# A change to a kernel

A Trainium2 kernel in raw Bass. Each change is traced through the code before it is run; then its result is given, and at the end why.

## The inputs

From the reference program:

~~~python
D_MODEL = 1024
BATCH = 1
SEQ = 512
DEPTH = 1
DEC_BATCH = 8
DEC_SEQ = 8
PAST_LEN = 2048
PAGE_SIZE = 128
SSM_WIDTH = D_MODEL // 2
SSM_GROUP = 16
SSM_GROUPS = SSM_WIDTH // SSM_GROUP
SSM_STATE = 64
DT_MIN = 0.001
DT_MAX = 0.1
SWA_HEADS = 8
SWA_KV_HEADS = 2
SWA_REP = SWA_HEADS // SWA_KV_HEADS
SWA_HEAD_DIM = 64
SWA_WIDTH = SWA_HEADS * SWA_HEAD_DIM
SWA_KV_WIDTH = SWA_KV_HEADS * SWA_HEAD_DIM
WINDOW = 128
REL_BUCKETS = 32
REL_MAX_DIST = 128
MEM_TOKENS = 256
MEM_HEADS = 4
MEM_HEAD_DIM = 128
MEM_WIDTH = MEM_HEADS * MEM_HEAD_DIM
N_BRANCHES = 3
IN_SPLITS = (SSM_WIDTH, SWA_WIDTH, SWA_KV_WIDTH, SWA_KV_WIDTH, MEM_WIDTH)
IN_COLS = sum(IN_SPLITS) + N_BRANCHES * D_MODEL
N_EXPERT_GROUPS = 4
EXPERTS_PER_GROUP = 8
N_EXPERTS = N_EXPERT_GROUPS * EXPERTS_PER_GROUP
TOP_K_IN_GROUP = 2
D_EXPERT = D_MODEL // 4
EPS = 1e-6
NEG_INF = -1e30
kernel_name = 'hybrid_s5_swa_sink_memx_hmoe_step'
~~~

The reference program's inputs, by name, type and shape:

~~~text
x_prompt: float32 [1, 512, 1024]
x_sample: float32 [8, 8, 1024]
cache_swa_k: float32 [1, 8, 128, 2, 64]
cache_swa_v: float32 [1, 8, 128, 2, 64]
state_ssm_re: float32 [1, 8, 32, 64]
state_ssm_im: float32 [1, 8, 32, 64]
cache_mem_k: float32 [1, 8, 256, 4, 128]
cache_mem_v: float32 [1, 8, 256, 4, 128]
mem_prompt: float32 [1, 256, 1024]
norm1_g: float32 [1, 1024]
w_in: float32 [1, 1024, 4864]
lam_re: float32 [1, 32, 64]
lam_im: float32 [1, 32, 64]
log_dt: float32 [1, 32]
bm_re: float32 [1, 32, 64, 16]
bm_im: float32 [1, 32, 64, 16]
cm_re: float32 [1, 32, 16, 64]
cm_im: float32 [1, 32, 16, 64]
d_skip: float32 [1, 512]
w_glu: float32 [1, 512, 512]
b_glu: float32 [1, 512]
sinks: float32 [1, 8]
rel_table: float32 [32, 8]
mem_norm_g: float32 [1, 1024]
w_mem_kv: float32 [1, 1024, 1024]
w_br_ssm: float32 [1, 512, 1024]
w_br_swa: float32 [1, 512, 1024]
w_br_mem: float32 [1, 512, 1024]
w_out: float32 [1, 1024, 1024]
norm2_g: float32 [1, 1024]
w_rg: float32 [1, 1024, 4]
b_rg: float32 [1, 4]
w_rexp: float32 [1, 1024, 32]
b_rexp: float32 [1, 32]
w_e_gate: float32 [1, 32, 1024, 256]
w_e_up: float32 [1, 32, 1024, 256]
w_e_down: float32 [1, 32, 256, 1024]
final_norm_g: float32 [1024]
~~~

## The kernel

This version passes the check below. Parts that the changes do not touch are left out, as marked.

~~~python
from contextlib import ExitStack
import concourse.bass as bass
from concourse import mybir
F32 = mybir.dt.float32
F32R = mybir.dt.float32r
U32 = mybir.dt.uint32
I32 = mybir.dt.int32
ALU = mybir.AluOpType
ACT = mybir.ActivationFunctionType
AX = mybir.AxisListType.X
P = 128
D = 1024
KT = D // P
NP_, NB, NQ = 512, 8, 8
T = NP_ + NB * NQ
TT = 5
ROWS = [128, 128, 128, 128, 64]
WROWS, WTOK = [64, 128, 128, 128, 128], [512, 0, 128, 256, 384]
TH = T // 2
G, CH, ST = 32, 16, 64
# ... lines 21 to 26 left out
NE, DE = 32, 256
PAIRS = 2 * T
RB = 64
OVER = 20
BLK = NE + OVER
NPAIR, NPAIR_ALL = NE // 2, BLK // 2
NOROW = 4096
WB = 2048
NBLOCKS = 35
# ... lines 36 to 38 left out
MAGIC = 12582912.0
O_W = 0
O_X = 8192
# ... lines 42 to 45 left out
H_AT = [O_H + (t + 1) % TT * D for t in range(TT)]
# ... lines 47 to 51 left out
O_ID = 31328
# ... lines 53 to 55 left out
O_A = 34336
# ... lines 57 to 68 left out
A_S = A_TAIL
# ... lines 70 to 80 left out
A_WG = [O_W + 2048, O_W + 4096, O_A + 4096, O_A + 6144, O_A + 10240]
# ... lines 82 to 129 left out
def piece_of(n, i):
    for off, dims, first, many in SLOTS_E[n % NSLOT]:
        if first <= 512 * i < first + many:
            if dims[-1][1] < 512:
                return off, dims
            rest = 512 * i - first
# ... lines 136 to 140 left out
def plan_chunks():
    chunks = []
    for first, end in ((0, NPAIR), (NPAIR, NPAIR_ALL)):
        for i in range(first, end):
            parts = [[("gu", i, h, x) for x in range(2)] for h in range(2)]
            if i > first:
# ... lines 147 to 151 left out
CHUNK_AT = {name: n for n, name in enumerate(CHUNKS)}
N_MAIN = 6 * NPAIR
# ... lines 154 to 164 left out
R_SIDE = R_TM + 192
R_SEL = [O_X + 4096 + 128 * t for t in range(4)] + [R_SIDE]
assert R_SIDE + 512 <= O_A
R_NB, R_RA, R_OB, R_FL, R_OV = _take(96), _take(10), _take(10), _take(10), _take(10)
R_W0, R_W1, R_SS = _take(TT), _take(TT), _take(16)
R_RH = _take(256)
# ... lines 171 to 183 stand in the diff
assert 10 * OVER <= 40 * TT
assert _at[0] <= O_H and R_MK + 64 * TT <= O_RS
def plan_jobs():
# ... lines 187 to 209 left out
    return {j: i for i, j in enumerate(jobs)}
# ... lines 211 to 216 left out
FILL = [2, 1, 1, 1, 1, 1, 1, 1, 1, 1, 2, 1, 4, 4, 4, 4]
def pieces_at(step):
    first = sum(FILL[:step])
    return PIECES[first:first + FILL[step]] if step < len(FILL) else PIECES[first:]
# ... lines 221 to 225 left out
BRANCH_BLOCKS = []
# ... lines 227 to 230 left out
def block_index(block):
    if block[0] == "w":
        return NBLOCKS - 4 + block[1]
    return NBLOCKS - 4 - len(BRANCH_BLOCKS) + BRANCH_BLOCKS.index(block)
def last_piece(block):
    return [q for q in PIECES if piece_block(q) == block][-1]
def is_high_only(b):
    first = NBLOCKS - 4 - len(BRANCH_BLOCKS)
    return first <= b < NBLOCKS - 4 and BRANCH_BLOCKS[b - first][0] == "h"
# ... lines 240 to 247 left out
SAMPLE = [n for n, unit in enumerate(UNITS) if unit[0] in ("ws", "ms")]
SWA = [n for n, unit in enumerate(UNITS) if unit[0] in ("w", "ws")]
J = plan_jobs()
def build(nc, small, ssm, h0, xT, x, memT, mem, wstream, wexp, bias, sbias, skT, sv, mkT, mv, cache_k, cache_v,
# ... lines 252 to 256 left out
    y_d = nc.dram_tensor("expert_rows", [PAIRS, D], F32)
# ... lines 258 to 264 left out
    with ExitStack() as ctx:
# ... lines 266 to 274 left out
        def at(off, *dims, p0=0, pn=P):
            return view(sb, off, dims, p0, pn)
        def r32(off, n):
            return view(sr, off, ((1, n),))
        def pat(i, off, *dims, p0=0, pn=P):
            return bass.AP(ps[i], p0 * 1024 + off, [[1024, pn]] + [[s, n] for s, n in dims])
        ident = at(O_ID, (1, 128))
# ... lines 282 to 290 left out
        ld_row = [sem(f"ld_row{t}") for t in range(TT)]
        squares, consts_set, gx_ready, xn_ready = sem("squares"), sem("consts_set"), sem("gx_ready"), sem("xn_ready")
# ... lines 293 to 320 left out
        xt_ps, xT_sb, gu_ps, th_ready, hid_ready, hT_ps, hT_sb, y_ps, y_copied = (
            sem(n) for n in ("xt_ps", "xT_sb", "gu_ps", "th_ready", "hid_ready", "hT_ps", "hT_sb", "y_ps", "y_copied"))
        rootf, y_sum, y_done, y_st = (sem(n) for n in ("rootf", "y_sum", "y_done", "y_st"))
        more_ps, diag_w = sem("more_ps"), sem("diag_w")
        cleared, slot_oh, slot_ps, y_half, y_hi, y_lo = (sem(n) for n in (
            "cleared", "slot_oh", "slot_ps", "y_half", "y_hi", "y_lo"))
# ... lines 327 to 331 left out
        def filled(eng, job):
            eng.wait_ge(ps_ready, J[job] + 1)
        def free_count(job):
            return J[job] // 4 + 1
        def wait_pos(eng, sem_, count):
            if count > 0:
                eng.wait_ge(sem_, count)
        def gate_slot(j):
            return O_UG + j * T if j < EARLY else O_PW + (j % 3) * T
# ... lines 341 to 346 stand in the diff
            def do(self, ins, to=None, value=None):
                to = self.step if to is None else to
                ins.then_inc(to, 1)
                self.count[id(to)] = self.count.get(id(to), 0) + 1
                self.last = (to, self.count[id(to)] if value is None else value)
            def free(self, ins, job):
                self.do(ins, ps_free[pair(job)], free_count(job))
            def settle(self):
                self.eng.wait_ge(*self.last)
        @block.sync
        def _(sp):
# ... lines 358 to 365 left out
            for t in range(TT):
                R = ROWS[t]
                sp.dma_start(at(A_XR[t], (1, D), pn=R), x[t * 128:t * 128 + R, :]).then_inc(ld_row[t], 16)
            sp.dma_start(at(A_XR[4], (1, D), p0=64, pn=64), x[512:576, :]).then_inc(ld_row[4], 16)
# ... lines 370 to 382 left out
            def chunk(n, e):
                kind, i, h, x = CHUNKS[n]
                o = 4096 if kind == "d" else 2048 * h
                for off, dims, first, many in SLOTS_E[n % NSLOT]:
                    src = wexp[e, :, o + first:o + first + many]
# ... lines 388 to 421 left out
                chunk(n, 2 * CHUNKS[n][1] + CHUNKS[n][3])
            def load_gain():
# ... lines 424 to 442 stand in the diff
                    e = sp.value_load(at(M_IDX + 64 + j, (1, 1), pn=1).bitcast(I32), min_val=0, max_val=NE - 1)
                    sp.wait_ge(ew_used, n + 1 - NSLOT)
                    chunk(n, e)
                sp.wait_ge(xt_ps, NPAIR_ALL)
                load_gain()
# ... lines 448 to 451 left out
            for n, t in enumerate(ORDER):
                R = WROWS[t]
                sp.wait_ge(y_done, n + 1)
                sp.dma_start(out_y[WTOK[t]:WTOK[t] + R, :], at(H_AT[t], (1, D), pn=R)).then_inc(y_st, 16)
            sp.wait_ge(y_st, 16 * TT)
        @block.tensor
        def _(pe):
# ... lines 459 to 462 left out
            def weights():
# ... lines 464 to 473 left out
            def mm(*a, **kw):
                return signed(nc.tensor.matmul(*a, **kw))
            def three(out, w_hi, w_lo, x_hi, x_lo, start, stop, n=TH, steps=None):
                hi, lo = ((n, 1), (n, 1)) if steps is None else ((s, 2) for s in steps)
                x_hi, x_lo = view(sr, x_hi, (hi, (1, n))), view(sr, x_lo, (lo, (1, n)))
                mm(out, r32(w_hi, 128), x_hi, start=start, stop=False)
                mm(out, r32(w_hi, 128), x_lo, start=False, stop=False)
                return mm(out, r32(w_lo, 128), x_hi, start=False, stop=stop)
            def turn_tile(*a):
                return signed(nc.tensor.transpose(*a))
# ... lines 484 to 498 left out
            def split_block(jobs, between=None):
                b = blocks_taken[0]
                w = weights()
                pe.wait_ge(lo_ready, LOWS.index(b) + 1)
                for i, job in enumerate(jobs):
# ... lines 504 to 507 left out
            def rows_of(job, off, w, wn, n, src, t, kts=KT, wstep=None, srcw=T):
                wstep = wn if wstep is None else wstep
                R = ROWS[t]
                for kt in range(kts):
                    last = mm(pat(pair(job), off, (1, n), pn=R), at(src + kt * srcw + t * 128, (1, R)),
                              at(w + kt * wstep, (1, n)), start=(kt == 0), stop=(kt == kts - 1))
                return last
# ... lines 515 to 538 left out
            for t in range(4):
                rows_of(f"u{t}", 256, wu[1], 256, 256, O_XG, t).then_inc(ps_ready, 1)
# ... lines 541 to 551 left out
            for t in range(TT - 1):
                take(f"kv{t}")
                rows_of(f"kv{t}", 0, w, 256, 256, O_XG, t).then_inc(ps_ready, 1)
# ... lines 555 to 565 left out
            pe.wait_ge(lo_ready, LOWS.index(XS[-1]) + 1)
# ... lines 567 to 626 left out
            for i in range(4):
                w = weights()
                take(f"mm{i}")
                pe.wait_ge(lo_ready, LOWS.index(f"mm{i}") + 1)
# ... lines 631 to 741 left out
            def rotate(n):
                pe.wait_ge(sel_ready, SAMPLE.index(n) + 1)
# ... lines 744 to 755 left out
            def piece(name):
# ... lines 757 to 762 left out
                if kind != "c":
                    pe.wait_ge(lo_ready, LOWS.index(blk) + 1)
# ... lines 765 to 775 left out
                else:
                    if name == "p0":
                        pe.wait_ge(lo_ready, LOWS.index("os") + 1)
                    if name == "p8":
                        pe.wait_ge(lo_ready, LOWS.index("om") + 1)
# ... lines 781 to 856 left out
            for b in range(4):
                job = f"w{b}1"
                take(job)
                pe.wait_ge(lo_ready, LOWS.index(("w", b)) + 1)
# ... lines 861 to 921 left out
            def turn_rows(i):
                pe.wait_ge(xg_ready[i % 2], 16 * ((i + 1) // 2))
                wait_pos(pe, xT_sb, i)
                for kt in range(KT):
                    last = turn_tile(pat(0, kt * 128, (1, 128)), at(M_XG + (i % 2) * 1024 + kt * 128, (1, 128)), ident)
                last.then_inc(xt_ps, 1)
# ... lines 928 to 945 left out
            def turn_hidden(i):
                pe.wait_ge(hid_ready, i + 1)
                wait_pos(pe, hT_sb, i)
                for c in range(2):
                    last = turn_tile(pat(2, c * 128, (1, 128)), at(M_HID + c * 128, (1, 128)), ident)
                last.then_inc(hT_ps, 1)
            def down(i):
# ... lines 953 to 955 left out
                for half in range(2):
# ... lines 957 to 961 left out
                    if i == NPAIR - 1 and half == 0:
                        last.then_inc(y_half, 1)
# ... lines 964 to 972 stand in the diff
                    R = WROWS[t]
# ... lines 974 to 979 stand in the diff
                    down(i - 1)
                gate_up(i, 0)
                if last:
                    own_rows(2)
                elif not first:
                    turn_hidden(i - 1)
                if i == NPAIR - 3:
# ... lines 987 to 992 left out
                if not first:
# ... lines 994 to 997 left out
            def pairs(i0, i1):
                if i0:
                    turn_rows(i0)
                for i in range(i0, i1):
# ... lines 1002 to 1043 stand in the diff
            with pe.If(many > 0):
                owed[:] = left
                own_rows(2, start=False)
                pe.wait_ge(oh2_ready, 1)
                for x in range(2):
                    for n in range(10):
                        R = WROWS[n % TT]
                        last = mm(pat(2, 512, (1, OVER // 2), p0=RB * x, pn=RB), at(R_TM + n * RB, (1, RB), pn=R),
                                  at(R_BV + n * OVER + x, (2, OVER // 2), pn=R), start=(n == 0), stop=(n == 9))
                last.then_inc(rows_ps, 1)
# ... lines 1054 to 1060 stand in the diff
            c = Chain(act, act_step)
            fn = nc.scalar.activation
            act.dma_start(at(O_SM + S_IN, (1, N_SMALL)), small).then_inc(ld["small"], 16)
# ... lines 1064 to 1067 left out
            act.dma_start(at(O_ID, (1, 128)), const[:, 0:128]).then_inc(ld["const"], 16)
# ... lines 1069 to 1074 left out
            for t in range(TT):
                R = ROWS[t]
                act.wait_ge(ld_row[t], 16 if t < TT - 1 else 32)
# ... lines 1078 to 1096 left out
            def high_x(part):
                dst, src, n = X_PARTS[part]
                fn(r32(dst, n), at(O_X + src, (1, n)), ACT.Copy).then_inc(hi_ready, 1)
            def early_high(b):
                act.wait_ge(w_ready[b % RING], 16 * loads_to(b))
                fn(r32(EARLY_HI[b], WB), at(raw_at(b), (1, WB)), ACT.Copy).then_inc(hi_ready, 1)
# ... lines 1103 to 1129 left out
            act.dma_start(y_d[:, :].rearrange("(p a) (h c) -> p (a h) c", p=P, c=512),
                          at(A_ZERO, (0, 2 * PAIRS // P), (1, 512))).then_inc(cleared, 16)
# ... lines 1132 to 1178 left out
            def high_weights(block):
# ... lines 1180 to 1183 left out
                fn(r32(high_at(block), 2048), at(raw_at(b), (1, WB)), ACT.Copy).then_inc(hi_ready, 1)
            def high_memory(i):
                b = MEM_BLOCK + i
                act.wait_ge(w_ready[b % RING], 16 * loads_to(b))
                fn(r32(A_MMH[i], WB), at(raw_at(b), (1, WB)), ACT.Copy).then_inc(hi_ready, 1)
            early_gate(1)
            act.wait_ge(memn, 1)
            fn(r32(A_MKH, 2048), at(A_MK, (1, 2048)), ACT.Copy).then_inc(hi_ready, 1)
# ... lines 1192 to 1307 left out
            def high(dst, src, n):
                fn(r32(dst, n), at(src, (1, n)), ACT.Copy).then_inc(hi_ready, 1)
            def high_sum(d):
                act.wait_ge(gate_used, 9 + d)
                for tiles in SUM_PARTS:
# ... lines 1313 to 1315 left out
                    else:
                        first, second = (sum_at(t, d, 1) for t in tiles)
# ... lines 1318 to 1377 left out
            def copy_x2T(t):
                R = WROWS[t]
# ... lines 1380 to 1387 left out
            for t in range(TT):
                R = WROWS[t]
# ... lines 1390 to 1400 left out
                fn(at(M_X2 + spare * 1024, (1, D), pn=R), at(H_AT[t], (1, D), pn=R), ACT.Square, accum_out=ss).then_inc(squares, 1)
# ... lines 1402 to 1405 left out
            last = at(M_X2, (1, D), pn=WROWS[4])
            fn(last, last, ACT.Copy, scale=at(R_SS + 4, (1, 1), pn=WROWS[4])).then_inc(x2_ready, 1)
# ... lines 1408 to 1410 left out
            def rows_turned(i):
                act.wait_ge(xt_ps, i + 1)
# ... lines 1413 to 1433 left out
            pairs(0, NPAIR)
            act.wait_ge(slot_oh, 3)
            act.wait_ge(y_sent[1], 16 * (NPAIR // 2 - 1))
            for half in range(2):
                act.wait_ge(*((y_ps, NPAIR) if half else (y_half, 1)))
                fn(r32(L_HI + half * 512, 512), pat(3, half * 512, (1, 512)), ACT.Copy, scale=at(L_W, (1, 1))).then_inc(y_hi, 1)
            with act.If(overflow(act) > 0):
                pairs(NPAIR, NPAIR_ALL)
            fn(at(R_SS + 15, (1, 1)), at(O_EPS, (1, 1)), ACT.Sqrt)
# ... lines 1443 to 1450 stand in the diff
        @block.vector
        def _(dve):
            c = Chain(dve, vec_step)
            v = nc.vector
            def sm(k, n=32, p0=0, pn=P):
                return at(O_SM + S_T + 32 * k, (1, n), p0=p0, pn=pn)
            def op(ins, settle=True):
                c.do(ins)
                if settle:
                    c.settle()
# ... lines 1461 to 1475 left out
            op(v.tensor_scalar(sm(8), sm(7), 1.0 / 6.283185307179586, MAGIC, ALU.mult, ALU.add))
            op(v.tensor_scalar(sm(8), sm(8), MAGIC, None, ALU.subtract))
# ... lines 1478 to 1486 left out
            for t in range(TT):
                R = ROWS[t]
                op(v.tensor_scalar(at(O_DG + t * 128, (1, R), pn=R), at(O_ID, (1, R), pn=R), at(O_RS + t, (1, 1), pn=R), None,
# ... lines 1490 to 1500 left out
            for j in range(2, 9):
# ... lines 1502 to 1506 left out
                op(v.tensor_tensor(pw(pr, j), sm(7), sm(8), ALU.subtract), False)
# ... lines 1508 to 1511 left out
            op(v.tensor_scalar(sm(9), pw(pr, 1), 1.0, None, ALU.subtract))
# ... lines 1513 to 1536 left out
            def low_x(part):
                hi, src, n = X_PARTS[part]
                dve.wait_ge(hi_ready, HIGHS.index(f"x{part}") + 1)
                v.tensor_tensor(r32(O_X + src, n), at(O_X + src, (1, n)), r32(hi, n).bitcast(F32), ALU.subtract).then_inc(lo_ready, 1)
            def early_low(b):
                dve.wait_ge(hi_ready, HIGHS.index(b) + 1)
                v.tensor_tensor(r32(raw_at(b), WB), at(raw_at(b), (1, WB)), r32(EARLY_HI[b], WB).bitcast(F32),
                                ALU.subtract).then_inc(lo_ready, 1)
# ... lines 1545 to 1645 left out
            for have in (1, 2, 4):
                top = (have - 1) * G
                many = (32, have), (1, G)
# ... lines 1649 to 1668 left out
            def carry(k, n):
                many = (224, n), (32, 7), (1, G)
                ends = (8 * G, n), (0, 7), (1, G)
                first = A_S + (8 * k - 1) * G
# ... lines 1673 to 1717 left out
            def low_memory(what, src, hi):
                dve.wait_ge(hi_ready, HIGHS.index(what) + 1)
                v.tensor_tensor(r32(src, 2048), at(src, (1, 2048)), r32(hi, 2048).bitcast(F32), ALU.subtract).then_inc(lo_ready, 1)
# ... lines 1721 to 1783 left out
            def divide(n):
                kind, a, b = UNITS[n]
                if kind in ("w", "ws"):
                    dve.wait_ge(exp_ready, SWA.index(n) + 1)
# ... lines 1788 to 1837 left out
            def low(what, src, hi, n):
                k = HIGHS.index(what) + 1
                dve.wait_ge(hi_ready, k)
                v.tensor_tensor(r32(src, n), at(src, (1, n)), r32(hi, n).bitcast(F32), ALU.subtract).then_inc(lo_ready, 1)
            def low_weights(block):
                low(block, raw_at(block_index(block)), high_at(block), WB)
            def low_sum(d):
                for k, tiles in enumerate(SUM_PARTS):
                    src = O_TH + d * T + WTOK[tiles[0]]
                    dve.wait_ge(hi_ready, HIGHS.index(("m", d, k)) + 1)
# ... lines 1848 to 1852 left out
                    v.tensor_tensor(lo, x, hi.bitcast(F32), ALU.subtract).then_inc(lo_ready, 1)
# ... lines 1854 to 1929 left out
            def choose(t):
# ... lines 1931 to 1946 left out
                if R < P:
# ... lines 1948 to 1959 left out
            def place_rows(t):
                R, mk = WROWS[t], R_MK + 32 * t
# ... lines 1962 to 1968 left out
            def select_first(t):
                R, mk, sel, tmp = WROWS[t], R_MK + 32 * t, R_SEL[t], R_SIDE + 128
# ... lines 1971 to 1977 left out
            def first_turned():
# ... lines 1979 to 1987 left out
                dve.sem_inc(xt_ps, 1)
                dve.sem_inc(xT_sb, 1)
            def add_table(t):
                filled(dve, f"tb{t}")
                tb, part = at(R_TB, (1, 32)), pat(pair(f"tb{t}"), 0, (1, 32))
                if t == 0:
                    c.free(v.tensor_scalar(tb, part, -1.0, float(NOROW), ALU.mult, ALU.add), f"tb{t}")
                elif t < TT - 1:
                    c.free(v.scalar_tensor_tensor(tb, part, -1.0, tb, ALU.mult, ALU.add), f"tb{t}")
                else:
                    c.free(v.scalar_tensor_tensor(at(M_IDX, (32, 2), (1, NPAIR)).bitcast(U32), pat(pair(f"tb{t}"), 0, (16, 2), (1, 16)),
                                                  -1.0, at(R_TB, (16, 2), (1, 16)), ALU.mult, ALU.add), f"tb{t}")
                c.settle()
# ... lines 2001 to 2009 stand in the diff
            c.do(v.tensor_tensor(at(M_WR, (40, KT), (1, 40)), at(M_WR, (40, KT), (1, 40)), at(M_GT, (1, KT), (0, 40)),
                                 ALU.mult), wr_ready)
# ... lines 2012 to 2042 left out
            op(v.tensor_tensor(at(R_GE, (4, n5), (1, 4)), at(R_LG, (40, n5), (1, 4)), at(R_GM, (8, n5), (0, 4)), ALU.subtract), False)
            c.do(v.tensor_tensor(at(R_ED, (1, n5)), at(R_EM + 1, (8, n5)), at(R_EM, (8, n5)), ALU.subtract), gate_d)
            c.settle()
            def whole(dst, src, n, less):
                op(v.tensor_scalar(at(dst, (1, n)), at(src, (1, n)), 1.0 / RB, -(less + RB / 2 - 0.5) / RB, ALU.mult, ALU.add))
                op(v.tensor_scalar(at(dst, (1, n)), at(dst, (1, n)), MAGIC, None, ALU.add))
                op(v.tensor_scalar(at(dst, (1, n)), at(dst, (1, n)), MAGIC, None, ALU.subtract))
# ... lines 2050 to 2052 left out
            op(v.tensor_tensor(at(ovo, (1, 32)), at(inc, (1, 32)), at(nb, (1, 32)), ALU.subtract))
            op(v.tensor_tensor(at(R_TM, (32, OVER), (1, 32)), at(inc, (0, OVER), (1, 32)), at(R_IOTA, (1, OVER), (0, 32)), ALU.is_le))
            op(v.tensor_reduce(at(R_TM, (1, OVER)), at(R_TM, (32, OVER), (1, 32)), AX, ALU.add))
            op(v.tensor_scalar(at(R_TM, (1, OVER)), at(R_TM, (1, OVER)), float(NE - 1), None, ALU.min))
# ... lines 2057 to 2059 left out
            op(v.tensor_reduce(at(R_W0, (1, n5)), at(R_GE, (4, n5), (1, 4)), AX, ALU.add), False)
            op(v.tensor_scalar(at(R_W1, (1, n5)), at(R_ED, (1, n5)), 1.0, None, ALU.add))
            op(v.tensor_tensor(at(R_W0, (1, n5)), at(R_W0, (1, n5)), at(R_W1, (1, n5)), ALU.mult))
            op(v.reciprocal(at(R_W0, (1, n5)), at(R_W0, (1, n5))))
            op(v.tensor_scalar(at(R_W0, (1, n5)), at(R_W0, (1, n5)), 0.5, None, ALU.mult))
            op(v.tensor_tensor(at(R_W1, (1, n5)), at(R_W0, (1, n5)), at(R_ED, (1, n5)), ALU.mult))
# ... lines 2066 to 2072 left out
                v.tensor_tensor(hid, th, u, ALU.mult).then_inc(hid_ready, 1)
            def result(i):
                dve.wait_ge(y_ps, i + 1)
# ... lines 2076 to 2083 stand in the diff
                mkw = L_TMP
                for k, w in enumerate((R_W0, R_W1)):
                    op(v.tensor_tensor(at(mkw + 10 * k, (2, TT), (1, 2)), at(R_MK + 32 * n5 * k + NE - 2, (32, TT), (1, 2)),
                                       at(w, (1, TT), (0, 2)), ALU.mult), k == 1)
                for t in range(TT):
                    R = WROWS[t]
                    for k, dst in enumerate((L_ONE, L_OH[t])):
# ... lines 2091 to 2093 left out
                    op(v.tensor_tensor(at(L_OH[t], (1, 128), pn=R), at(L_OH[t], (1, 128), pn=R), at(L_ONE, (1, 128), pn=R), ALU.add))
                dve.sem_inc(slot_oh, 1)
            def pick_slots():
# ... lines 2097 to 2102 stand in the diff
                dve.wait_ge(xt_ps, NPAIR)
                c.do(v.tensor_tensor(view(sr, L_SEL, ((RB, 10), (1, RB))), at(R_IOTA, (0, 10), (1, RB)),
                                     at(L_TMP, (1, 10), (0, RB)), ALU.is_equal), slot_oh, 3)
            def pairs(i0, i1):
                for i in range(i0, i1 - 1):
# ... lines 2108 to 2110 left out
                    if i == NPAIR - 4:
                        weight_diagonals()
                        weigh_slots()
                    if i == NPAIR - 2:
# ... lines 2115 to 2124 stand in the diff
                dve.wait_ge(opened, list(SEEDED).index(t) + 1)
                c.do(v.scalar_tensor_tensor(pat(PICKED[t], 0, (1, D), pn=R), at(A_WG[t] + D, (1, D), pn=R),
                                            at(R_W1 + t, (1, 1), pn=R), at(A_WG[t], (1, D), pn=R), ALU.mult, ALU.add), seeded)
            def low_rows(half):
                dve.wait_ge(y_hi, half + 1)
# ... lines 2130 to 2137 stand in the diff
            with dve.If(overflow(dve) > 0):
                dve.wait_ge(y_lo, 2)
                result(NPAIR - 1)
# ... lines 2141 to 2144 left out
                op(v.tensor_scalar(ov, fl, 1.0, None, ALU.is_ge), False)
                op(v.scalar_tensor_tensor(ob, fl, -1.0, ob, ALU.add, ALU.add), False)
                op(v.scalar_tensor_tensor(ra, fl, -float(RB), ra, ALU.mult, ALU.add))
# ... lines 2148 to 2155 left out
                numbers(R_TB, NPAIR, OVER // 2)
                pairs(NPAIR, NPAIR_ALL)
                result(NPAIR_ALL - 1)
                dve.wait_ge(y_sent[1], 16 * (NPAIR_ALL // 2))
                for dst, n in ((L_HI, 1024), (L_LO, 1024), (L_SEL, 640)):
# ... lines 2161 to 2194 stand in the diff
        def _(pool):
            stores = [0]
            def store(dst, src):
# ... lines 2198 to 2228 left out
            pool.dma_start(at(A_MV, (D, 2), (1, D)), mem.rearrange("(t p) d -> p t d", p=P)).then_inc(ld["mem"], 16)
# ... lines 2230 to 2247 left out
            for a in range(2):
                for part, src in enumerate((mkT, mv)):
                    if part or a:
                        filled(pool, f"{'S' if part else 'O'}{UNITS.index(('ms', a if part else a - 1, 0))}")
                    for b4 in range(4):
                        pool.dma_start(at(A_MK + b4 * 1024, (1, 1024)), src[4 * a + b4]).then_inc(ld_kv[b4], 16)
            for t in range(TT):
                R = WROWS[t]
                if t == TT - 2:
                    pool.wait_ge(lo_ready, LOWS.index(("m", 4, 2)) + 1)
                    pool.dma_start(at(M_WR, (1, 368)), wr).then_inc(ld["wr"], 16)
                    pool.dma_start(at(M_G2, (1, D)), bass.AP(rows.tensor, rows.offset, [[0, P], [1, D]])).then_inc(ld["rows"], 16)
                    pool.dma_start(at(R_TRI, (1, N_CONST - 128)), const[:, 128:N_CONST]).then_inc(ld["rows"], 16)
                filled(pool, "p7" if t < TT - 2 else "p15")
                if t == TT - 1:
                    pool.wait_ge(lo_ready, LOWS.index(("m", 7, 2)) + 1)
                pool.dma_start(at(H_AT[t], (1, D), pn=R), x[WTOK[t]:WTOK[t] + R, :])\
                    .then_inc(ld_kv[t] if t < TT - 1 else ld_x4, 16)
            for t in range(TT):
                R = WROWS[t]
                if t == TT - 1:
# ... lines 2269 to 2271 left out
                    nc.gpsimd.tensor_tensor(at(M_X2, (1, D), pn=R), at(H_AT[t], (1, D), pn=R), at(M_G2, (1, D), pn=R),
                                            ALU.mult).then_inc(x2_gain, 1)
                pool.wait_ge(x2_ready, t + 1)
                pool.dma_start(x2_d[WTOK[t]:WTOK[t] + R, :], at(M_X2 + (t % 2) * 1024, (1, D), pn=R)).then_inc(x2_out[t % 2], 16)
# ... lines 2276 to 2278 left out
            def gather(i):
                wait_pos(pool, xt_ps, i - 1)
# ... lines 2281 to 2284 left out
            def scatter(i):
# ... lines 2286 to 2288 left out
                pool.indirect_dma_start(
                    out=y_d[:, :], out_offset=bass.IndirectOffsetOnAxis(at(M_IDX + i, (1, 1)).bitcast(U32), 0),
# ... lines 2291 to 2300 left out
                        scatter(i - 1)
            pairs(0, NPAIR)
            for s in range(2):
# ... lines 2304 to 2310 stand in the diff
                pairs(NPAIR, NPAIR_ALL)
                scatter(NPAIR_ALL - 1)
                for s in range(2):
                    pool.wait_ge(y_sent[s], 16 * (NPAIR_ALL // 2))
            pool.wait_ge(out_st, 16 * stores[0])
def columns_block(w, cols):
    w = w[:, cols]
    return w.reshape(-1, P, w.shape[1]).transpose(1, 0, 2).reshape(P, -1)
def kernel(**inputs):
# ... lines 2320 to 2324 left out
    cat, tile = np.concatenate, np.tile
    def dup(v):
        return cat([v.T, v.T])
    order = [4 * kv + 2 * pair_ + side for kv in range(2) for side in range(2) for pair_ in range(2)]
    small = cat([
        dup(a["lam_re"][0]), dup(a["lam_im"][0]), tile(a["log_dt"][0], (P, 1)),
        a["norm1_g"][0].reshape(KT, P).T, a["mem_norm_g"][0].reshape(KT, P).T, a["b_glu"][0].reshape(4, P).T,
        tile(a["d_skip"][0].reshape(G, CH).T, (8, 1)), tile(a["sinks"][0][order], (P, 1)),
        tile(np.repeat(a["sinks"][0].reshape(2, 4).T, NQ, axis=0), (4, 1))], axis=1)
    bm_re, bm_im = (a[n][0].transpose(1, 0, 2).reshape(ST, -1) for n in ("bm_re", "bm_im"))
    cm_re, cm_im = (a[n][0].transpose(2, 0, 1).reshape(ST, -1) for n in ("cm_re", "cm_im"))
    ssm = cat([cat([m, m]) for m in (bm_re, bm_im, cm_re, cm_im)], axis=1)
    s_re, s_im = (a[n][0].transpose(2, 0, 1).reshape(ST, -1) for n in ("state_ssm_re", "state_ssm_im"))
    h0 = np.stack([cat([s_re, s_im]), cat([s_im, s_re])], axis=1)
    x = cat([a["x_prompt"][0], a["x_sample"].reshape(-1, D)])
    xT = x.reshape(T, KT, P).transpose(2, 1, 0).reshape(P, -1)
    memT = a["mem_prompt"][0].reshape(MEM, KT, P).transpose(2, 1, 0).reshape(P, -1)
    w_in, w_kv = a["w_in"][0], a["w_mem_kv"][0]
    at = np.cumsum([0, 512, 512, 256, 512])
    ar = np.arange
    blocks = [columns_block(w_in, ar(256 * i, 256 * i + 256)) for i in range(2)]
    blocks += [columns_block(w_in, ar(at[2], at[3]))]
    blocks += [columns_block(w_in, ar(at[1] + 256 * i, at[1] + 256 * i + 256)) for i in range(2)]
    gates = at[4]
    blocks += [columns_block(w_in, ar(gates + 256 * i, gates + 256 * i + 256)) for i in range(4)]
    blocks += [columns_block(w_in, ar(at[3] + 256 * i, at[3] + 256 * i + 256)) for i in range(2)]
    gate_blocks = [columns_block(w_in, ar(gates + D + 256 * i, gates + D + 256 * i + 256)) for i in range(8)]
    blocks += gate_blocks[:EARLY // 2]
    blocks += [columns_block(w_kv, ar(256 * i, 256 * i + 256)) for i in range(4)]
    blocks += [columns_block(a["w_glu"][0], ar(512))]
    def products(w, i):
        return cat([columns_block(w, ar(128 * d, 128 * d + 128)) for d in range(4 * i, 4 * i + 4)], axis=1)
# ... lines 2357 to 2360 left out
    blocks += [columns_block(a["w_out"][0], ar(256 * i, 256 * i + 256)) for i in range(4)]
    wstream = np.stack(blocks)
    gu = cat([a["w_e_gate"][0], a["w_e_up"][0]], axis=2).reshape(NE, KT, P, 2 * DE).transpose(0, 2, 1, 3).reshape(NE, P, -1)
    dn = a["w_e_down"][0].reshape(NE, 2, P, D).transpose(0, 2, 1, 3).reshape(NE, P, -1)
    wexp = cat([gu, dn], axis=2)
    n = ar(P)
    far = 16 + (np.log(np.maximum(n, 1).astype(f32) / f32(16)) / f32(np.log(8.0)) * f32(16)).astype(np.int32)
    bucket = np.where(n < 16, n, np.minimum(far, 31))
    table = cat([a["rel_table"], np.full((1, 8), -1e30, f32)])
    def biases(rows, keys):
        dist = rows[:, None] + P - keys[None, :]
        return table[np.where((dist >= 0) & (dist < P), bucket[np.clip(dist, 0, P - 1)], 32)]
    bias = biases(ar(P), ar(256)).transpose(0, 2, 1)[:, order].reshape(P, -1)
    sb_ = biases(ar(NQ), ar(136)).transpose(0, 2, 1).reshape(NQ, 2, 4, 136)
    own_head = np.repeat(np.eye(4, dtype=f32), NQ, axis=0)
    sbias = tile(cat([sb_.transpose(2, 0, 1, 3).reshape(32, -1), own_head], axis=1), (4, 1))
    ck, cv = (a[m][0].reshape(NB, P, P) for m in ("cache_swa_k", "cache_swa_v"))
    skT = ck.transpose(2, 0, 1)
# ... lines 2379 to 2385 stand in the diff
    rows = cat([a["norm2_g"][0], a["final_norm_g"]])[None]
    wr = cat([a["w_rg"][0], np.zeros((D, 4), f32), a["w_rexp"][0]], axis=1)
    wr_bias = cat([a["b_rg"][0], np.full(4, -3e38, f32), a["b_rexp"][0]])
    wr = cat([columns_block(wr, ar(40)), tile(wr_bias, (P, 1)), a["norm2_g"][0].reshape(KT, P).T], axis=1)
    ins = dict(small=small, ssm=ssm, h0=h0, xT=xT, x=x, memT=memT, mem=a["mem_prompt"][0], wstream=wstream, wexp=wexp, bias=bias, sbias=sbias,
               skT=skT, sv=sv, mkT=mkT, mv=mv, cache_k=ck, cache_v=cv, const=const.astype(f32), rows=rows, wr=wr)
    outs = dict(out_y=(T, D), out_kvp=(P, 256), out_mem=(MEM, 1024), out_sk=(NB, P, P), out_sv=(NB, P, P),
                out_ssm=(P, 9 * G))
# ... lines 2394 to 2404 left out
    return (y[:NP_].reshape(1, NP_, D), y[NP_:].reshape(NB, NQ, D),
            kvp[:, :P].reshape(1, 1, P, 2, 64), kvp[:, P:].reshape(1, 1, P, 2, 64),
            st[0, 0][None, None], st[1, 0][None, None],
            mem[:, :512].reshape(1, 1, MEM, MH, 128), mem[:, 512:].reshape(1, 1, MEM, MH, 128),
            r["out_sk"].reshape(1, NB, P, 2, 64), r["out_sv"].reshape(1, NB, P, 2, 64),
            st[0, 1:][None], st[1, 1:][None])
~~~

## The check

Each version is built for the chip and then run in the instruction-level simulator with its race detector on. The run must end, and the outputs must be finite and agree with the reference within bounds. A version can fail by a data race, a semaphore race, a deadlock, NaN or inf, wrong values, a read of memory that it has not written, or a refusal by the build. The simulator fills memory that was never written with NaN and refuses most reads of bytes that still belong to an earlier tile.

## Change 1, to the kernel above

~~~diff
--- before.py
+++ after.py
@@ -171,13 +171,12 @@
 _at[0] = O_H7
 R_EV, R_TB = _take(256), _take(64)
 R_BV, R_CNT = R_LG, R_TM
-R_DG = R_SEL[0]
-PE_TILES = {2: 0, 4: 2}
-SEEDED = {1: 1, 3: 3, 0: 1}
-PICKED = {**SEEDED, **PE_TILES}
+R_DG, R_SPREAD, R_BOTH = R_SEL[0], R_SEL[1], R_SEL[2]
+SEEDED = {1: 1, 3: 3, 4: 1}
+PICKED = {2: 0, 0: 2, **SEEDED}
 LOADED = [1, 3, 2, 4, 0]
-SUMMED = [1, 2, 3, 4, 0]
 ORDER = [1, 3, 2, 0, 4]
+SUMMED = [1, 2, 3, 0, 4]
 L_HI, L_LO, L_SEL, L_W = M_YO + 1024, M_XGT, M_XG + 1024, R_SS + 13
 L_ONE, L_TMP = O_TH + 2048, R_TB + 32
 L_OH = [R_SIDE + 128 * t for t in range(4)] + [R_SEL[3]]
@@ -341,6 +340,8 @@
         def overflow(eng):
             eng.wait_ge(idx_ready, 2)
             return eng.value_load(at(M_IDX + 64 + OVER, (1, 1), pn=1).bitcast(I32), min_val=0, max_val=OVER)
+        def rows_in(eng, t, loads=1):
+            eng.wait_ge(ld_row[t], 16 * ((1 if t < TT - 1 else 2) + loads))
         class Chain:
             def __init__(self, eng, step):
                 self.eng, self.step, self.count, self.last = eng, step, {}, None
@@ -424,19 +425,18 @@
                 sp.dma_start(at(M_GF, (1, D)), bass.AP(rows.tensor, rows.offset + D, [[0, P], [1, D]])).then_inc(ld["gf"], 16)
             def load_results():
                 for t in LOADED:
-                    R = WROWS[t]
-                    for k in range(2):
-                        sp.dma_start(at(A_WG[t] + k * D, (1, D), pn=R),
-                                     y_d[k * T + WTOK[t]:k * T + WTOK[t] + R, :]).then_inc(ld_row[t], 16)
+                    first, many = 2 * WTOK[t], 2 * WROWS[t] // P
+                    sp.dma_start(at(A_WG[t], (1, many * D)),
+                                 y_d[first:first + many * P, :].rearrange("(p k) d -> p (k d)", k=many)).then_inc(ld_row[t], 16)
+            sp.wait_ge(xt_ps, NPAIR)
+            load_gain()
             sp.wait_ge(y_sent[0], 16 * (NPAIR // 2))
             sp.wait_ge(y_sent[1], 16 * (NPAIR // 2 - 1))
             sp.wait_ge(ew_used, CHUNK_AT["d", NPAIR - 2, 0, 1] + 1)
             load_results()
-            sp.wait_ge(xt_ps, NPAIR)
-            load_gain()
             with sp.If(overflow(sp) > 0):
                 for t in range(TT):
-                    sp.wait_ge(ld_row[t], 48 if t < TT - 1 else 64)
+                    rows_in(sp, t)
                 sp.wait_ge(added, 1)
                 for n in range(N_MAIN, len(CHUNKS)):
                     j = 2 * (CHUNKS[n][1] - NPAIR) + CHUNKS[n][3]
@@ -964,9 +964,10 @@
                 last.then_inc(y_ps, 1)
                 owed.append((ew_used, 2))
             def own_rows(t, start=True):
+                R = WROWS[t]
                 for half in range(2):
-                    mm(pat(PE_TILES[t], half * 512, (1, 512)), ident, at(H_AT[t] + half * 512, (1, 512)), start=start,
-                       stop=not start)
+                    mm(pat(PICKED[t], half * 512, (1, 512), pn=R), at(O_ID, (1, R), pn=R),
+                       at(H_AT[t] + half * 512, (1, 512), pn=R), start=start, stop=not start)
             def slot_weights():
                 pe.wait_ge(slot_oh, 1)
                 for t in range(TT):
@@ -974,6 +975,8 @@
                     last = mm(pat(2, 768, (1, 1)), at(L_OH[t], (1, 128), pn=R), at(O_ONE, (1, 1), pn=R),
                               start=(t == 0), stop=(t == TT - 1))
                 last.then_inc(slot_ps, 1)
+                turn_tile(pat(2, 512, (1, WROWS[0])), at(R_SPREAD, (1, P), pn=WROWS[0]),
+                          at(O_ID, (1, WROWS[0]), pn=WROWS[0])).then_inc(slot_ps, 1)
             def body(i, first, last):
                 if last:
                     turn_hidden(i - 1)
@@ -1002,42 +1005,43 @@
                     body(i, first=(i == i0), last=(i == i1 - 1))
                 down(i1 - 1)
             pairs(0, NPAIR)
-            def picked(t):
+            def picked(t, stop=False):
+                R = WROWS[t]
                 for half in range(2):
                     for k, y in enumerate((L_HI, L_LO)):
-                        last = mm(pat(PICKED[t], half * 512, (1, 512)), r32(L_SEL + WTOK[t], 128), r32(y + half * 512, 512),
-                                  start=False, stop=(t in SEEDED and k == 1))
+                        last = mm(pat(PICKED[t], half * 512, (1, 512), pn=R), r32(L_SEL + WTOK[t], R),
+                                  r32(y + half * 512, 512), start=False, stop=(stop and k == 1))
                 return last
             def opening(t):
                 for half in range(2):
-                    last = mm(pat(PICKED[t], half * 512, (1, 512)), r32(L_SEL + WTOK[t], 128), r32(L_HI, 512),
-                              start=True, stop=False)
+                    last = mm(pat(PICKED[t], half * 512, (1, 512)), r32(L_SEL, 128), r32(L_SEL, 512), start=True, stop=False)
                 last.then_inc(opened, 1)
             def picked_on_seed(t):
                 pe.wait_ge(seeded, list(SEEDED).index(t) + 1)
-                picked(t).then_inc(more_ps, 1)
-            def first_choice(t):
-                pe.wait_ge(ld_row[t], 48 if t < TT - 1 else 64)
+                picked(t, stop=True).then_inc(more_ps, 1)
+            def rows_of(t, weights):
+                rows_in(pe, t)
+                R = WROWS[t]
                 for half in range(2):
-                    last = mm(pat(PE_TILES[t], half * 512, (1, 512)), at(R_DG + list(PE_TILES).index(t) * 128, (1, 128)),
-                              at(A_WG[t] + half * 512, (1, 512)), start=False, stop=True)
+                    last = mm(pat(PICKED[t], half * 512, (1, 512), pn=R), at(weights, (1, R)), at(A_WG[t] + half * 512, (1, 512)),
+                              start=False, stop=True)
                 last.then_inc(more_ps, 1)
             def sums():
-                own_rows(4)
-                pe.wait_ge(y_lo, 1)
+                pe.wait_ge(slot_oh, 3)
                 opening(1)
+                own_rows(0)
                 pe.wait_ge(y_lo, 2)
                 opening(3)
                 picked(2)
                 picked_on_seed(1)
-                pe.wait_ge(diag_w, 1)
-                first_choice(2)
+                pe.wait_ge(diag_w, 2)
+                rows_of(2, R_DG)
                 picked_on_seed(3)
-                picked(4)
-                first_choice(4)
+                picked(0)
                 pe.wait_ge(y_done, 1)
-                opening(0)
-                picked_on_seed(0)
+                opening(4)
+                rows_of(0, R_BOTH)
+                picked_on_seed(4)
             many, left = overflow(pe), list(owed)
             with pe.If(many < 1):
                 sums()
@@ -1054,7 +1058,7 @@
                 pairs(NPAIR, NPAIR_ALL)
                 pe.wait_ge(y_lo, 5)
                 for t in range(TT):
-                    pe.wait_ge(ld_row[t], 80 if t < TT - 1 else 96)
+                    rows_in(pe, t, loads=2)
                 sums()
         @block.scalar
         def _(act):
@@ -1443,8 +1447,8 @@
             for n, t in enumerate(ORDER):
                 R = WROWS[t]
                 ss = at(R_SS + 8 + t, (1, 1), pn=R)
-                act.wait_ge(*((more_ps, SUMMED.index(t) + 1) if t in SEEDED else (y_sum, list(PE_TILES).index(t) + 1)))
-                total = pat(PICKED[t], 0, (1, D), pn=R) if t in SEEDED else at(H_AT[t], (1, D), pn=R)
+                act.wait_ge(*((y_sum, 1) if t == 2 else (more_ps, SUMMED.index(t) + 1)))
+                total = at(H_AT[t], (1, D), pn=R) if t == 2 else pat(PICKED[t], 0, (1, D), pn=R)
                 fn(at(M_JUNK, (1, D), pn=R), total, ACT.Square, accum_out=ss).then_inc(squares, 1)
                 act.wait_ge(squares, 2 * TT + 3 + n)
                 fn(ss, ss, ACT.Sqrt, scale=1.0 / D, bias=at(O_EPS, (1, 1), pn=R)).then_inc(rootf, 1)
@@ -2001,9 +2005,10 @@
             def numbers(src, col, n):
                 f, z = at(src, (1, n)), at(R_TB + 32, (1, n))
                 op(v.tensor_scalar(f, f, -1.0, float(NOROW), ALU.mult, ALU.add))
-                op(v.tensor_scalar(z, f, float(T), -float(T), ALU.is_ge, ALU.mult), False)
                 op(v.tensor_copy(at(M_IDX + col, (1, n)).bitcast(U32), f))
-                op(v.tensor_tensor(z, z, f, ALU.add))
+                op(v.tensor_scalar(z, f, 0.5, -0.25, ALU.mult, ALU.add))
+                op(v.tensor_scalar(z, z, MAGIC, None, ALU.add))
+                op(v.tensor_scalar(z, z, MAGIC, None, ALU.subtract))
                 c.do(v.tensor_copy(at(M_IDX + 32 + col, (1, n)).bitcast(U32), z), idx_ready)
             op(v.memset(at(R_LG, (1, 40 * TT)), 0.0), False)
             dve.wait_ge(ld["wr"], 16)
@@ -2076,8 +2081,10 @@
                 wait_pos(dve, y_sent[i % 2], 16 * (i // 2))
                 v.tensor_copy(at(M_YO + (i % 2) * 1024, (1, 1024)), pat(3, 0, (1, 1024))).then_inc(y_copied, 1)
             def weight_diagonals():
-                for n, t in enumerate(PE_TILES):
-                    c.do(v.tensor_scalar(at(R_DG + n * 128, (1, 128)), ident, at(R_W0 + t, (1, 1)), None, ALU.mult))
+                R = WROWS[0]
+                op(v.tensor_scalar(at(R_DG, (1, 128)), ident, at(R_W0 + 2, (1, 1)), None, ALU.mult), False)
+                for k, w in enumerate((R_W0, R_W1)):
+                    c.do(v.tensor_scalar(at(R_SPREAD + k, (2, R), pn=R), at(O_ID, (1, R), pn=R), at(w, (1, 1), pn=R), None, ALU.mult))
                 c.settle()
                 dve.sem_inc(diag_w, 1)
             def weigh_slots():
@@ -2097,6 +2104,8 @@
                 dve.wait_ge(slot_ps, 1)
                 c.do(v.tensor_copy(at(L_W, (1, 1)), pat(2, 768, (1, 1))), slot_oh, 2)
                 c.settle()
+                dve.wait_ge(slot_ps, 2)
+                c.do(v.tensor_copy(at(R_BOTH, (1, WROWS[0])), pat(2, 512, (1, WROWS[0]))), diag_w, 2)
                 op(v.tensor_copy(at(L_W + 1, (1, 1)), at(M_IDX + 32 + NPAIR - 1, (1, 1)).bitcast(U32)), False)
                 op(v.tensor_scalar(at(L_TMP, (1, 10)), at(R_IOTA, (1, 10)), -float(RB), None, ALU.mult))
                 op(v.tensor_scalar(at(L_TMP, (1, 10)), at(L_TMP, (1, 10)), at(L_W + 1, (1, 1)), None, ALU.add))
@@ -2115,10 +2124,10 @@
                         pick_slots()
                 result(i1 - 2)
                 hidden(i1 - 1)
-            def add_first(t, rows_landed):
+            def add_first(t, loads=1):
                 R = WROWS[t]
                 acc = at(A_WG[t], (1, D), pn=R)
-                dve.wait_ge(ld_row[t], rows_landed)
+                rows_in(dve, t, loads)
                 op(v.scalar_tensor_tensor(acc, acc, at(R_W0 + t, (1, 1), pn=R), at(H_AT[t], (1, D), pn=R), ALU.mult, ALU.add))
             def seed(t):
                 R = WROWS[t]
@@ -2130,8 +2139,9 @@
                 v.scalar_tensor_tensor(r32(L_LO + half * 512, 512), pat(3, half * 512, (1, 512)), at(L_W, (1, 1)),
                                        r32(L_HI + half * 512, 512).bitcast(F32), ALU.mult, ALU.subtract).then_inc(y_lo, 1)
             pairs(0, NPAIR)
+            add_first(1)
             low_rows(0)
-            add_first(1, 48)
+            add_first(3)
             low_rows(1)
             dve.sem_inc(added, 1)
             main, c = c, Chain(dve, over_step)
@@ -2161,34 +2171,33 @@
                     v.memset(r32(dst, n).bitcast(F32), 0.0).then_inc(y_lo, 1)
                 dve.wait_ge(ld["gf"], 32)
                 for t in range(TT):
-                    dve.wait_ge(ld_row[t], 80 if t < TT - 1 else 96)
-                add_first(1, 80)
+                    rows_in(dve, t, loads=2)
+                add_first(1, loads=2)
+                add_first(3, loads=2)
             c = main
             def combine(t):
                 R = WROWS[t]
-                dve.wait_ge(ld_row[t], 48 if t < TT - 1 else 64)
+                rows_in(dve, t)
                 dve.wait_ge(more_ps, SUMMED.index(t) + 1)
                 c.do(v.scalar_tensor_tensor(at(H_AT[t], (1, D), pn=R), at(A_WG[t] + D, (1, D), pn=R), at(R_W1 + t, (1, 1), pn=R),
                                             pat(PICKED[t], 0, (1, D), pn=R), ALU.mult, ALU.add), y_sum)
             def finish(t):
                 R = WROWS[t]
                 h, ss = at(H_AT[t], (1, D), pn=R), at(R_SS + 8 + t, (1, 1), pn=R)
-                total = pat(PICKED[t], 0, (1, D), pn=R) if t in SEEDED else h
+                total = h if t == 2 else pat(PICKED[t], 0, (1, D), pn=R)
                 dve.wait_ge(rootf, ORDER.index(t) + 1)
                 if t == ORDER[0]:
                     dve.wait_ge(ld["gf"], 16)
                 op(v.reciprocal(ss, ss))
                 c.do(v.scalar_tensor_tensor(h, total, ss, at(M_GF, (1, D), pn=R), ALU.mult, ALU.mult), y_done)
             seed(1)
-            add_first(3, 48)
             seed(3)
-            add_first(0, 48)
+            add_first(4)
             finish(1)
-            seed(0)
+            seed(4)
             combine(2)
             finish(3)
             finish(2)
-            combine(4)
             finish(0)
             finish(4)
         @block.gpsimd
@@ -2304,7 +2313,7 @@
                 pool.wait_ge(y_sent[s], 16 * (NPAIR // 2 - s))
             with pool.If(overflow(pool) > 0):
                 for t in range(TT):
-                    pool.wait_ge(ld_row[t], 48 if t < TT - 1 else 64)
+                    rows_in(pool, t)
                 scatter(NPAIR - 1)
                 pool.wait_ge(idx_ready, 3)
                 pool.wait_ge(ld["gf"], 16)
@@ -2379,7 +2388,7 @@
     sv = cv.transpose(1, 0, 2).reshape(P, -1)
     mkT = a["cache_mem_k"][0].transpose(0, 3, 2, 1).reshape(NB, P, -1)
     mv = a["cache_mem_v"][0].reshape(NB, 2, P, 512).transpose(0, 2, 1, 3).reshape(NB, P, -1)
-    pid = NOROW - cat([k * T + WTOK[t] + ar(P)[:, None] for T_ in (T, 0) for k in (0, T_ // T) for t in range(TT)], axis=1)
+    pid = NOROW - cat([n * (WTOK[t] + ar(P)[:, None]) + k * (n - 1) for n in (2, 1) for k in range(2) for t in range(TT)], axis=1)
     turn, eighth = ar(RB) % 4 + ar(RB) // 32 * 4, ar(RB) // 4 % 8
     row = 8 * turn + np.where(turn % 2 == 0, eighth, 7 - eighth)
     const = cat([np.eye(P), np.triu(np.ones((P, P)), 1), tile(ar(64), (P, 1)), tile(ar(32) // 8, (P, 1)), pid, tile(row, (P, 1))], axis=1)
~~~

### Trace

1. Hunks in order.
- Names: `R_SPREAD`, `R_BOTH` at `R_SEL[1]`, `R_SEL[2]`; `SEEDED = {1: 1, 3: 3, 4: 1}`; `PICKED` gives tile 2 ps0 and tile 0 ps2; `SUMMED = [1, 2, 3, 0, 4]`.
- `rows_in`: threshold 16*(x loads + result loads) on `ld_row[t]`.
- SP: one result DMA per tile in a row-interleaved layout; `load_gain` is earlier.
- PE: `own_rows` by R, a transpose into ps2 column 512, `picked`, `opening`, new `rows_of`, new `sums`, overflow waits.
- ACT: waits and sources of totals.
- DVE: `numbers`, `weight_diagonals`, `pick_slots`, `add_first`, overflow, tail order.
- Pool: waits. Host: `pid`.

2. Row numbering. Is `pid` consistent with scatter and gather? The first ten columns (n=2) are NOROW-(2*token+k), the next ten (n=1) are NOROW-token, in the old k, t order. The greatest used row is 2*575+1 = 1151 = PAIRS-1. `add_table` writes the first 16 index columns from the pair rows and the second 16 from tokens. The widths stay the same.

3. `numbers`: does `f*0.5-0.25` plus MAGIC give the token? f=0 gives -0.25, so 0; f=1 gives 0.25, so 0; f=1151 gives 575.25, so 575. An empty slot 4096 gives 2047.75, so 2048. That is beyond 575. Each step settles before the next reads z. The gather's bound is left out; 2048 and the former 3520 are both above any T-row bound.

4. Result load. t=1: first=0, many=2, so partition p receives rows 2p and 2p+1: first choice at offset 0, second at D. t=4: first=768, rows 768..1023. t=0: first=1024, many=1, partition p receives row 1024+p, token 512+p//2, choice p%2. The destination is 128 partitions by 1024, inside the column range used earlier. The source `(k d)` merges because its row step is D. `y_d` was zeroed before scatters, so unfilled rows are not NaN.

5. Counts. t=1: 16 from x plus 16 is 32; `rows_in` gives 16*(1+1)=32. t=4: 16*(2+1)=48. With loads=2: 48 and 64. All waiters on PE, DVE, SP and Pool use this formula. ACT's old 16/32 waits concern only x. No stale 80 remains in the diff.

6. Combined weights. `at(R_SPREAD + k, (2, R), pn=R)` sets [m, 2m+k] = w_k[m], and the two writes fill all 128 columns of 64 partitions. The transpose with a 64x64 identity gives [128, 64] in ps2, so `R_BOTH[p, m]` is w_{p%2}[m] at m=p//2. That matches step 4. Stationary [128,64] against `A_WG[0]` [128,512] gives 64 rows. Each output half stays in one bank, and PSUM sources and destinations are fp32.

7. Does the transpose collide with DVE's read of column 768? Both lie in ps2's second bank, and DVE's first wait is `slot_ps` 1, met before the transpose. The DVE loop calls `pick_slots` at i=14. The loop's result and hidden calls are partly left out, but the epilogue `result(i1 - 2)`, `hidden(i1 - 1)` fixes their pattern: `result(13)` and `hidden(14)` come earlier. Their PE producers, `down(13)` and `gate_up(14)`, follow the slot work at the `NPAIR - 3` site. MATMULs complete in program order, so the transpose is over by then. The 768 sum was already complete when the transpose cleared the bank's bits.

8. Inputs of that transpose: `slot_weights` waits `slot_oh` 1, raised after `weight_diagonals` settled. `R_DG` now has 128 columns, and the former second half becomes `R_SPREAD`. `R_BOTH` takes `R_SEL[2]`, between that and `L_OH[4]=R_SEL[3]`. Other users of those bytes may be in omitted lines, and `R_TM`'s 640 columns start elsewhere.

9. Early `opening(1)` on ps1 after `slot_oh` 3 instead of `y_lo` 1: can gate/up still be read? `down(15)` needs the transposed hidden tile, which needs `hid_ready` 16, raised by the DVE multiply after ACT's `th`. So ps1 is consumed. `L_SEL` itself is covered by `slot_oh` 3, is 640 wide, and is read by `opening` only to 512. Its 0/1 products are finite and are overwritten by the seed, while the bits stay set.

10. `own_rows(0)` starts ps2 before `y_lo`. First bank: `hT_ps` was read before `down(15)`. Second bank: DVE reads column 768 and then 512 before the `slot_oh` 3 instruction. The second read signals `diag_w`, not `slot_oh`, but VectorE is strict FIFO and settled operations stand between. `start=True` covers 64 partitions, as do `picked(0)` and `rows_of(0)`, so the accumulation group is consistent. `opening(3)` keeps `y_lo` 2, after both readers of ps3.

11. Sequence by hand. Opened 1 (tile 1), 2 (tile 3), 3 (tile 4) equals the `SEEDED` order. `more_ps` 1..5 is tiles 1,2,3,0,4, equal to `SUMMED`. DVE: seed 1, seed 3, `add_first(4)`, finish 1, seed 4, combine 2, finish 3,2,0,4. `finish(1)` needs `more_ps` 1 through ACT and `ld["gf"]` 16; PE then passes `y_done` 1, opens ps1, and seed 4 proceeds. ACT's read of ps1 precedes `rootf` 1. There is no cycle, and the banks alternate safely.

12. Moved `add_first(1)` before the low rows and `(3)` between them: SP needs scatters 0..14 and `ew_used` for d,14. `result(14)` is within `pairs`, and PE reaches the last down product alone. Thus no deadlock. Overflow reload waits `added`, after both settled in-place sums, then repeats both with loads=2.

13. `load_gain` now precedes the `y_sent` and `ew_used` waits. Is `M_GF` still in use? Its address is left out. The overflow path issues it after only `xt_ps` NPAIR_ALL, and Pool waits `gf` before regathering, which points to the gather buffer; both buffers are turned at `xt_ps` 16. The early load appears ordered.

14. Does redefining `rows_of` break an older call? Its printed calls run long before, and the same scope already has a binding, so no unbound name arises. `picked(0)` uses 64 legal float32r columns, ending at `L_SEL+576`.

15. Nothing found fails. The riskiest new access is `own_rows(0)` into ps2 over the slot-weight and spread reads; `pe.wait_ge(slot_oh, 3)` closes it. The remaining doubt lies in the omitted addresses of `M_GF` and the users of `R_SEL[2]`. The forecast is a pass.

Verdict before the run: it passes the check (chance of passing: 83 in 100).

### Result

The version passed the check. It also gave the right result on a Trainium2 chip.

## Why change 1 passed

A near version failed with a data race:

~~~text
PsumBankConflict: PSUM bank conflict (core 0): Activation READ(ps3) and the earlier PE WRITE(ps3) both use PSUM bank 6, partitions 0-31, and nothing orders them: the earlier instruction is PE instruction #3874 and engine Activation is only synchronized with PE instructions through #3872.
Prior Instruction I-5868 :  PE Matmult out=[dt.float32@ps3_set:[[1024, 128], [1, 512]]] in=[dt.float32r@sr2_set+9792:[[17504, 128], [1, 512]], dt.float32r@sr0_set+11520:[[12800, 128], [1, 128]]] start_tensor_calc=False stop_tensor_calc=True tile_size=(128, 128) tile_position=(0, 0) 
[cut]
~~~

From that version to this one:

~~~diff
--- before.py
+++ after.py
@@ -177,4 +177,5 @@
 LOADED = [1, 3, 2, 4, 0]
 ORDER = [1, 3, 2, 0, 4]
+SUMMED = [1, 2, 3, 0, 4]
 L_HI, L_LO, L_SEL, L_W = M_YO + 1024, M_XGT, M_XG + 1024, R_SS + 13
 L_ONE, L_TMP = O_TH + 2048, R_TB + 32
@@ -1447,5 +1448,5 @@
                 R = WROWS[t]
                 ss = at(R_SS + 8 + t, (1, 1), pn=R)
-                act.wait_ge(*((y_sum, 1) if t == 2 else (more_ps, n + 1)))
+                act.wait_ge(*((y_sum, 1) if t == 2 else (more_ps, SUMMED.index(t) + 1)))
                 total = at(H_AT[t], (1, D), pn=R) if t == 2 else pat(PICKED[t], 0, (1, D), pn=R)
                 fn(at(M_JUNK, (1, D), pn=R), total, ACT.Square, accum_out=ss).then_inc(squares, 1)
@@ -2178,5 +2179,5 @@
                 R = WROWS[t]
                 rows_in(dve, t)
-                dve.wait_ge(more_ps, ORDER.index(t))
+                dve.wait_ge(more_ps, SUMMED.index(t) + 1)
                 c.do(v.scalar_tensor_tensor(at(H_AT[t], (1, D), pn=R), at(A_WG[t] + D, (1, D), pn=R), at(R_W1 + t, (1, 1), pn=R),
                                             pat(PICKED[t], 0, (1, D), pn=R), ALU.mult, ALU.add), y_sum)
~~~

The place most easily broken is the shared counter `more_ps`, whose increments come in PE's order, not in the output order. In `sums()` they come after `picked_on_seed(1)`, `rows_of(2, R_DG)`, `picked_on_seed(3)`, `rows_of(0, R_BOTH)` and `picked_on_seed(4)`. That gives tiles 1, 2, 3, 0, 4 the values 1 to 5. `ORDER` is `[1, 3, 2, 0, 4]`, so tile 3 is the second total but the third increment. The line `(more_ps, SUMMED.index(t) + 1)` makes ACT wait for 3.

The near version waited for `n + 1`, which is 2 for tile 3. `rows_of(2, R_DG)` already meets that, while the products into ps3 may still run. The message agrees: ACT reads ps3, PE #3874 writes it, and ACT is synchronized only through #3872. The printed matmul has start False, stop True and output offset 0, which fits the `L_LO` product of the first half in `picked(3, stop=True)`. #3872 is likely the last matmul of `rows_of(2, R_DG)`.

For tiles 1, 0 and 4 both formulas agree. In `combine(2)` both give 2, so that edit changes no value. The message reports that nothing orders ACT's read of ps3 against the PE write to the same bank and partitions; the Trainium skill's PSUM page states that accesses by two engines to one bank and quadrant must be kept apart by a semaphore.

The trace in hindsight. The forecast was right. Step 11 decided it: it listed the `more_ps` increments as tiles 1, 2, 3, 0, 4 and matched them to `SUMMED`, the exact point where the near version fails. It did not spell out that tile 3 needs 3 while its place in `ORDER` would give 2. Step 7 inferred the loop's calls and the slot work's site from left-out lines. Steps 8 and 13 left other users of `R_SEL[2]` and the address of `M_GF` open. The pass found no fault there on the paths it ran; whether it took the overflow branch is not shown.

To carry over. When a change reorders the producers behind one counting semaphore, list its increments in the producer's program order and check every consumer's threshold against that list, not against the consumer's own loop index.
